# A change to a kernel

A Trainium2 kernel in raw Bass. Each change is traced through the code before it is run; then its result is given, and at the end why.

## The inputs

From the reference program:

~~~python
D_MODEL = 1024
BATCH = 1
SEQ = 256
DEPTH = 2
HEAD_DIM = 64
N_HEADS_TOTAL = D_MODEL // HEAD_DIM
N_SB_HEADS = N_HEADS_TOTAL // 4
DIL_GROUPS = ((128, 1), (512, 4), (2048, 16))
N_DIL_GROUPS = len(DIL_GROUPS)
HEADS_PER_GROUP = (N_HEADS_TOTAL - N_SB_HEADS) // N_DIL_GROUPS
N_DIL_HEADS = HEADS_PER_GROUP * N_DIL_GROUPS
D_DIL = N_DIL_HEADS * HEAD_DIM
D_DIL_OUT = HEADS_PER_GROUP * HEAD_DIM
D_SB = N_SB_HEADS * HEAD_DIM
D_IN = 3 * D_DIL + 3 * D_SB + 2 * D_MODEL
D_FF = 128 * ((8 * D_MODEL // 3 + 127) // 128)
ROPE_THETA = 500000.0
ROPE_DIM = HEAD_DIM // 4
Q_BLOCK = 128
RMS_EPS = 1e-6
ROPE_THETA_2 = 10000.0
NORM_EPS = 1e-6
NEG = -1e30
BRANCH_W = D_MODEL // 2
N_BRANCH = 4
NSA_HEADS = BRANCH_W // HEAD_DIM
NSA_KV = 2
NSA_R = NSA_HEADS // NSA_KV
CMP_LEN = 32
CMP_STRIDE = 16
CMP_HIDDEN = 256
SEL_LEN = 64
SEL_TOPK = 16
NSA_WINDOW = 512
SEL_Q_CHUNK = 32
FORCE_BONUS = 1e3
SWA_HEADS = BRANCH_W // HEAD_DIM
SWA_KV = 2
SWA_R = SWA_HEADS // SWA_KV
def setup_inputs(seed=0):
    out = dict(first_inputs(seed))
    for name, value in second_inputs(seed + 1).items():
        if name != "x":
            out[name + "_2"] = value
    return out
def setup_inputs(seed=0):
    import zlib
    import numpy as np
    out = dict(_drawn_inputs(seed))
    spreads = {}
    factors = {'swa_sinks_2': 5.754, 'conv_b_2': 4.17, 'conv_ln_b_2': 8.0, 'ffn_conv_b_2': 4.95}
    for name, (base, spread) in spreads.items():
        noise = np.random.default_rng([zlib.crc32(name.encode()), seed]).standard_normal(out[name].shape)
        drawn = base * np.exp(spread * noise) if base else spread * noise
        out[name] = jnp.asarray(drawn.astype(out[name].dtype))
    for name, factor in factors.items():
        out[name] = (out[name] * factor).astype(out[name].dtype)
    return out
~~~

## The kernel

This version passes the check below. Parts that the changes do not touch are left out, as marked.

~~~python
import numpy as np
import concourse.bass as bass
from concourse import mybir
from contextlib import ExitStack
F32 = mybir.dt.float32
F32R = mybir.dt.float32r
ALU = mybir.AluOpType
ACT = mybir.ActivationFunctionType
AX = mybir.AxisListType
P = 128
SEQ = 256
TT = SEQ // P
D = 1024
KC = D // P
DH = 64
FF = 2816
DEPTH = 2
EPS = 1e-6
BIG = 1e30
QSCALE = DH ** -0.5
ARENA = 12656
UNIT = 2048
UC = UNIT // KC
RING = 3
PAIRS = FF // UC
HALF = D // 2
# ... lines 27 to 39 left out
SWA_JOBS = NSA_H // 2
# ... lines 41 to 54 left out
BRC = 4
PAR_TILES = (16, 104, 96, 124, 124, 88, 88, 88, 88)
PAR_START = tuple(sum(PAR_TILES[:i]) for i in range(len(PAR_TILES)))
PAR_COLS = sum(PAR_TILES)
C_FFN1, C_MIX, C_FFN2, C_FINAL, C_MIXPRE, C_MIXPOST, C_FFNPRE, C_FFNPOST = 0, 16, 32, 48, 56, 72, 88, 104
C_CONVB, C_LNG, C_LNB, C_POOLS, C_POS = 120, 128, 136, 144, 152
C_CONVW = PAR_START[3]
# ... lines 62 to 68 stand in the diff
JOB_AT = 13
JOBS = SWA_JOBS + NSA_H
# ... lines 71 to 77 left out
BRANCH_ORDER = (2, 3, 1, 0)
FILLS = M2_W1 + NBR * 8
# ... lines 80 to 85 stand in the diff
BLK_STEPS = 8
SC_STEPS, SC_DEN = 4, 7
# ... lines 88 to 90 left out
def col_before(table, e):
    return sum(table[x] for x in COL_NORMS[:e])
# ... lines 93 to 150 left out
    return (np.eye(P, dtype=np.float32), np.ascontiguousarray(c1, np.float32), np.ascontiguousarray(c2, np.float32))
def hybrid_network(nc, A, ident_in, c1_in, c2_in, out):
    with ExitStack() as ctx:
        def sb(name, cols, dt=F32):
            return ctx.enter_context(nc.sbuf_tensor(name, [P, cols], dt))[:, :]
        def sem(name):
            return ctx.enter_context(nc.semaphore(name))
        def sems(name, n):
            return [sem(f"{name}{i}") for i in range(n)]
# ... lines 160 to 162 left out
        raw = view(sb("raw", RING * UNIT), s=RING, n=UNIT)
        whi = view(sb("whi", RING * UNIT, F32R), s=RING, n=UNIT)
        wlo = view(sb("wlo", RING * UNIT, F32R), s=RING, n=UNIT)
# ... lines 166 to 168 left out
        hhi = view(sb("hhi", KC * SEQ, F32R), c=KC, t=SEQ)
        phase(1)
        hlo = view(sb("hlo", KC * SEQ, F32R), c=KC, t=SEQ)
# ... lines 172 to 176 left out
        brhi = view(sb("brhi", 2 * BRC * SEQ, F32R), b=2, c=BRC, t=SEQ)
        phase(5)
        brlo = view(sb("brlo", 2 * BRC * SEQ, F32R), b=2, c=BRC, t=SEQ)
# ... lines 180 to 187 left out
        col_std, col_rec, col_tmp = (sb(n, 4) for n in ("col_std", "col_rec", "col_tmp"))
# ... lines 189 to 191 left out
        ones = sb("ones", P)
        consts = sb("consts", max(C1_N, C2_N))
        zeros = sb("zeros", 512, mybir.dt.bfloat16)
        eps_col = sb("eps_col", 1)
        gates = view(sb("gates", 16 * SEQ), c=16, t=SEQ)
        arena = sb("arena", ARENA)
        ps = ctx.enter_context(nc.psum_tensor("ps", [P, 8, 512], F32))[:, :, :]
        rstd_b = rstd[:, 0:SEQ]
# ... lines 200 to 205 left out
        xtok = view(arena[:, 0:TT * D], t=TT, n=D)
# ... lines 207 to 271 left out
        diag, diag1 = (view(x, t=TT, n=P) for x in (ssum, std[:, 0:SEQ]))
# ... lines 273 to 310 left out
        def bank(b, a=0, n=512):
            return ps[:, b, a:a + n]
        def banks(b, n):
            return ps.rearrange("p b n -> p (b n)")[:, b * 512:b * 512 + n]
        def par_col(c):
            return par[:, bass.ds(c, 1)]
        raw_ready = sems("raw_ready", RING)
# ... lines 318 to 325 stand in the diff
        x_turned, par_turned, par_ready, out_turned, out_copied_0, out_copied_1 = (
# ... lines 327 to 332 stand in the diff
        acc_done = sem("acc_done")
        gate_taken, act_done, scaled_done, up_taken, hid_hi, hid_ready = (
            sem(n) for n in ("gate_taken", "act_done", "scaled_done", "up_taken", "hid_hi", "hid_ready"))
        (unit_taken, rot_done, cos_done, sin_done, rope_done, s_half, s_done, s_taken, min_done, p_done, rec_done, p_normed,
         t_done, pt_taken, pv_done, ob_hi, ob_ready, gate_on, sb_z, sb_abs, sb_exp, sb_ln, sb_step, sb_after, sb_w,
         sb_wm, sb_pv, wp_done, gated, y_done, y_hi, y_ready) = (sem("m1_" + n) for n in (
# ... lines 339 to 341 left out
        (small_in, post_step, pad_zero, conv_first, conv_gate, conv_up,
# ... lines 343 to 346 left out
         pool_hi, pool_lo, gates_on, br_done, gated2, y2_done, y2_hi, y2_ready) = (sem("m2_" + n) for n in (
# ... lines 348 to 367 left out
        OUTPUTS = {1: (1, 0), 3: (1, 2), SWA_JOBS + 3: (1, 0), SWA_JOBS + 7: (1, 2)}
# ... lines 369 to 398 left out
            return f if f < 2 else 5 if f == 2 else (f - 3) % 2
        def bank2_free(f):
# ... lines 401 to 406 stand in the diff
                sp.wait_ge(lo_ready[slot], uses)
                sp.dma_start(raw[:, slot, 0:n].rearrange("p (k c) -> p k c", k=src.shape[1]), src) \
                    .then_inc(raw_ready[slot], 16)
            def block_of(w, l, r0, k, c0, n):
                return w.rearrange("l d c -> (l d) c")[bass.ds(l * w.shape[1] + r0, k * P), bass.ds(c0, n)] \
                    .rearrange("(k p) c -> p k c", p=P)
            def cols(w, l, c0, n=UC):
# ... lines 414 to 416 left out
            def ffn(l, uses, s0, w_gate, up0, w_up, w_down):
# ... lines 418 to 420 left out
                for p in range(1, PAIRS):
                    load(2, UNIT, uses(l, s0) + p - 1, cols(w_gate, l, p * UC))
                    if (l, s0, p) == (0, 0, 1) and uses is uses1:
                        for dst, src in par_loads:
                            sp.dma_start(dst, src).then_inc(par_in, 16)
                        sp.dma_start(consts[:, 0:C1_N], c1_in).then_inc(c1_in_s, 16)
                    load(0, UNIT, uses(l, s0) + p, cols(w_up, l, up0 + p * UC))
                    load(1, UNIT, uses(l, s0) + p, rows(w_down, l, (p - 1) * UC, UC // P))
                load(2, UNIT, uses(l, s0) + PAIRS - 1, rows(w_down, l, (PAIRS - 1) * UC, UC // P))
            def out_proj(l, uses, s, w):
                r = 0
                for k in OUT_CHUNKS:
# ... lines 433 to 442 stand in the diff
                for i in range(M1_PROJ):
                    load((s0 + i) % RING, UNIT, uses1(l, s0 + i), cols(A["w_in"], l, i * UC))
                for i, w in ((M1_PROJ, "w_proj_dil"), (M1_PROJ + 1, "w_proj_sb")):
                    load((s0 + i) % RING, UNIT, uses1(l, s0 + i), rows(A[w], l, 0, UNIT // D))
                out_proj(l, uses1, s0 + M1_OUT, A["w_out"])
                ffn(l, uses1, s0 + M1_END, A["ffn2_w_gate"], 0, A["ffn2_w_up"], A["ffn2_w_down"])
# ... lines 449 to 478 left out
            for n in range(2):
                half = slice(n * D // 2, (n + 1) * D // 2)
                sp.wait_ge(out_copied_1, n + 1)
                sp.dma_start(out[0, P:SEQ, half], otok[:, 1, half]).then_inc(out_s, 16)
            sp.wait_ge(out_s, 16 * 2 * TT)
        @block.tensor
        def _(pe):
# ... lines 486 to 491 left out
            def warm(n):
                for _ in range(n):
                    pe.matmul(bank(0), zeros[:, 0:P], zeros[:, :], start=True, stop=True, skip_group_check=True)
# ... lines 495 to 502 stand in the diff
                        c = k * UC + half * P
                        last = mm3(bank(b, half * SEQ, SEQ), whi[:, slot, c:c + P], wlo[:, slot, c:c + P], hhi[:, k, :],
                                   hlo[:, k, :], k == 0 and half == 0, k == KC - 1)
                    if k == KC - 1:
                        last.then_inc(used[slot], 1)
                for k in range(KC):
                    pe.wait_ge(h_ready, h_base + k + 1)
# ... lines 510 to 543 left out
            def project_tokens(slot, c0, n, width, o):
                for t in range(TT):
                    for k in range(KC):
                        c = k * width + c0
                        tok = slice(t * P, (t + 1) * P)
                        pe.matmul(o[:, t, :], hhi[:, k, tok], whi[:, slot, c:c + n], start=(k == 0), stop=False)
                        pe.matmul(o[:, t, :], hlo[:, k, tok], whi[:, slot, c:c + n], start=False, stop=False)
                        last = pe.matmul(o[:, t, :], hhi[:, k, tok], wlo[:, slot, c:c + n], start=False,
                                         stop=(k == KC - 1))
                return last
# ... lines 554 to 560 stand in the diff
                last.then_inc(stats_done, 1)
            def ffn(uses, f, start, odd, m=None):
                fp = f * PAIRS
# ... lines 564 to 581 left out
                        last.then_inc(used[slot], 1)
                start()
# ... lines 584 to 595 stand in the diff
                pe.wait_ge(hid_ready, fp + PAIRS)
                down(2, uses(0) + PAIRS - 1, 0, False, True)
# ... lines 598 to 605 left out
            def out_proj(uses, s, y_ready, y_before, m=None):
                kc = 0
                for n in OUT_CHUNKS:
# ... lines 609 to 623 left out
                    if not final or m is None:
                        last.then_inc(used[slot], 1)
# ... lines 626 to 635 stand in the diff
                widened(post_event(m), (diag,))
                warm(WARM_POST)
            def pre_start(m, units, hn):
# ... lines 639 to 653 left out
            for t, done in ((0, x_in_0), (1, x_in_1)):
                pe.wait_ge(done, 16)
                for c in range(KC):
                    last = pe.transpose(bank(4 + c // 2, (c % 2) * SEQ + t * P, P), xtok[:, t, c * P:(c + 1) * P], ident)
                    if t == 1:
                        last.then_inc(x_turned, 1)
                if t == 0:
                    n = PAR_TILES[0]
                    pe.wait_ge(gain_in, 16)
# ... lines 663 to 811 left out
            def mixer2(l):
                hn = 3 * DEPTH + 2 * l
# ... lines 814 to 859 left out
                def times_v(j):
                    done = sum(x < j for x in OUTPUTS)
# ... lines 862 to 870 left out
                    first, final = j < SWA_JOBS, j < SWA_JOBS or kind == 1
# ... lines 872 to 1030 left out
            for c in range(KC):
                pe.wait_ge(x_updated, KC * X_EVENTS + c + 1 - KC)
# ... lines 1033 to 1037 left out
        def _(act):
            for t, done in ((0, x_in_0), (1, x_in_1)):
                act.dma_start(xtok[:, t, :], A["x"][0, t * P:(t + 1) * P, :]).then_inc(done, 16)
            act.dma_start(parrow[0:PAR_TILES[0], 0, :], chunks("norm_ffn1")).then_inc(gain_in, 16)
            def split_hi(slot, uses, n=UNIT):
                act.wait_ge(raw_ready[slot], 16 * uses + 16)
                act.wait_ge(used[slot], uses)
# ... lines 1045 to 1051 stand in the diff
            def enter_norm(n, gain):
                for c in range(KC):
                    act.wait_ge(x_updated, KC * n + c + 1)
                    h_high(par_col(gain + c), c)
                    norm_squares(n, c)
            def column_roots(e, src, n=0):
                act.wait_ge(col_sum, col_before(COL_SUMS, e + 1))
                act.activation(col_std[:, n:n + TT], src, ACT.Sqrt, bias=eps_col).then_inc(col_root, 1)
            def keep_wide(e):
                act.wait_ge(col_wide, e + 1)
                act.activation(rstd_b, bank(3, 0, SEQ), ACT.Copy).then_inc(col_kept, 1)
            def column_norm(e, x_event, gain, split):
                for c in range(KC):
                    act.wait_ge(x_updated, KC * x_event + c + 1)
# ... lines 1066 to 1068 left out
                    act.activation(sq[:, c % 4, :], xT[:, c, :], ACT.Square).then_inc(col_sq, 1)
# ... lines 1070 to 1075 left out
            def final_norm(split):
                act.wait_ge(fold_ready, 1)
                column_norm(0, 3 * DEPTH, fold, split)
                column_roots(0, bank(2, 0, 2 * TT).rearrange("p (t n) -> p t n", n=2)[:, :, 0])
                act.wait_ge(col_step, 3)
# ... lines 1081 to 1087 stand in the diff
                if n == 0:
                    first_norm()
# ... lines 1090 to 1096 stand in the diff
                    act.activation(act_out, gate_sb, ACT.Silu).then_inc(act_done, 1)
                def hidden_hi(p, buf):
                    act.wait_ge(up_taken, fp + p + 1)
                    act.activation(hidhi[:, buf, :, :], hidf, ACT.Copy).then_inc(hid_hi, 1)
                activate(0)
                split_hi(0, uses(0) + 1)
                hidden_hi(0, 0)
                for it in range(0, (PAIRS - 1) // 2):
                    for j in range(2):
                        p = it * 2 + (j + 1)
                        split_hi(1, uses(0) + p)
                        activate(p)
                        split_hi(2, uses(0) + p)
                        split_hi(0, uses(0) + p + 1)
                        hidden_hi(p, (j + 1) % 2)
                        if f == 0 and p == PAR_PAIR:
                            turned_par()
# ... lines 1114 to 1144 stand in the diff
                    s = s0 + i + 2
                    n = D if i + 2 in (M1_OUT, M1_OUT + 1) else UNIT
                    split_hi(s % RING, uses1(l, s), n)
                def probabilities(n):
                    pair, t = job1_of(n)
                    act.wait_ge(min_done, l * M1_JOBS + n + 1)
                    for i in range(2):
                        x = s1_of(pair, t)[:, i, :]
                        act.activation(x, x, ACT.Exp, bias=mn1[:, pair, t, i:i + 1], scale=-1.0,
                                       accum_out=den1[:, pair, t, i:i + 1]).then_inc(p_done, 1)
                def normalize(n):
                    pair, t = job1_of(n)
                    act.wait_ge(rec_done, l * M1_JOBS + n + 1)
                    for i in range(2):
                        x = s1_of(pair, t)[:, i, :]
                        act.activation(x, x, ACT.Copy, scale=rec1[:, pair, t, i:i + 1]).then_inc(p_normed, 1)
                def turned(n):
                    act.wait_ge(t_done, l * M1_TURNS + n + 1)
                    if n:
                        act.wait_ge(pv_done, l * M1_TURNS + n)
# ... lines 1165 to 1185 stand in the diff
                    for g in SB_GATES.get(i, ()):
                        gate_unit(l, g)
                    if i == SB_AT + 1:
# ... lines 1189 to 1191 left out
                        act.activation(sb_a, sb_a, ACT.Exp, scale=-1.0).then_inc(sb_exp, 1)
                        act.wait_ge(sb_exp, l + 1)
                        act.activation(sb_a, sb_a, ACT.Ln, bias=1.0).then_inc(sb_ln, 1)
                next_split(M1_PROJ)
                gate_unit(l, M1_PROJ - 1)
                for c in range(KC):
# ... lines 1198 to 1200 left out
                    act.activation(hhi[:, c, :], mixed1[:, c, :], ACT.Copy, scale=0.5).then_inc(y_hi, 1)
                for i in range(M1_PROJ + 2, M1_END):
                    next_split(i)
            def gate_unit(l, i):
                act.wait_ge(unit_taken, l * M1_PROJ + i + 1)
                part = gates[:, 2 * (i - M1_GATE):2 * (i - M1_GATE) + 2, :]
                act.activation(part, part, ACT.Tanh, scale=0.5).then_inc(gate_on, 1)
# ... lines 1208 to 1222 left out
            def ffn_conv(uses, l):
# ... lines 1224 to 1226 left out
                def last_tap(p, w):
                    act.wait_ge((gate_taken, up_taken)[w], fp + p + 1)
                    act.wait_ge(scaled_done, fp + p)
                    for c in range(2):
                        ch = C_FCONV + l * (4 * FCH) + w * (FCH // 2) + p * 2 + c
                        act.activation(conv2[:, w, c, :], pad2[:, w, c, 2:], ACT.Identity, scale=par_col(ch + 2 * FCH),
                                       bias=par_col(ch + 3 * FCH)).then_inc(conv_first, 1)
# ... lines 1234 to 1266 left out
            def mixer2(l):
                def next_split(i):
                    n = {M2_AG: KC * 24, M2_OUT: D, M2_OUT + 1: D}.get(i + 2, UNIT)
                    split_hi((i + 2) % RING, uses2(l, i + 2), n)
                def probabilities(j):
                    n = l * JOBS + j
                    b = j % 2
                    act.wait_ge(mn2_step, mn_steps(l, j + 1))
                    for i in range(2):
                        for t, part in ((0, slice(0, P)), (1, slice(P, 3 * P))):
                            x = s2[:, b, i, part]
                            act.activation(x, x, ACT.Exp, bias=mn2[:, b, t, i:i + 1], scale=-1.0,
                                           accum_out=den2[:, b, t, i:i + 1]).then_inc(p2_done, 1)
                    if j < SWA_JOBS:
                        act.activation(es[:, b, :, :], dsk[:, b, :, :], ACT.Exp).then_inc(p2_done, 1)
                def normalize(j):
                    act.wait_ge(rec2_done, rec_steps(l, j + 1))
                    for i in range(2):
                        for t, part in ((0, slice(0, P)), (1, slice(P, 3 * P))):
                            x = s2[:, j % 2, i, part]
                            act.activation(x, x, ACT.Copy, scale=rec2[:, j % 2, t, i:i + 1]).then_inc(p2_normed, 1)
# ... lines 1288 to 1309 left out
                for i in range(M2_OUT):
# ... lines 1311 to 1344 left out
                    if i == POOL_AT + 1:
                        act.wait_ge(pool_mm, l + 1)
                        for g in range(4):
                            act.activation(brhi[:, 0, g, :], bank(5 + g // 2, (g % 2) * SEQ, SEQ), ACT.Copy,
                                           scale=par_col(C_POOLS + BRC * l + g)).then_inc(pool_hi, 1)
# ... lines 1350 to 1370 left out
                    if i == LN_AT + 5:
                        act.wait_ge(ln_step, l * 3 + 2)
                        for c in range(BRC):
                            act.activation(silu_out[:, c, :], conv_acc[:, c, :], ACT.Silu, scale=par_col(C_LNG + BRC * l + c),
                                           bias=par_col(C_LNB + BRC * l + c)).then_inc(silu_done, 1)
# ... lines 1376 to 1393 left out
            for n in range(2):
                half = slice(n * D // 2, (n + 1) * D // 2)
                act.wait_ge(out_turned, n + 1)
                act.activation(otok[:, 0, half], bank(n), ACT.Copy).then_inc(out_copied_0, 1)
# ... lines 1398 to 1401 left out
        def _(pool):
            pool.memset(zeros, 0.0).then_inc(setup_done, 1)
            pool.memset(ones, 1.0 / D).then_inc(setup_done, 1)
            pool.memset(eps_col, EPS).then_inc(setup_done, 1)
            pool.memset(neg_ones, -1.0).then_inc(setup_done, 1)
            pool.memset(zero_col, 0.0).then_inc(setup_done, 1)
            def sum_squares(n):
                for c in range(1, KC):
                    pool.wait_ge(sq_ready, KC * n + c + 1)
                    if c > 1:
                        pool.wait_ge(ssum_step, n * (KC - 1) + c - 1)
                    pool.tensor_tensor(ssum, sq[:, 0, :] if c == 1 else ssum, sq[:, c % 4, :], ALU.add) \
# ... lines 1414 to 1427 stand in the diff
                ffn(2 * l + 1, 3 * l + 2)
            def zero(dst, done):
                column = zero_col.unsqueeze(2).broadcast_to(dst.shape)
                pool.tensor_tensor(dst, column, column, ALU.add).then_inc(done, 1)
            def ffn_conv(l):
                fp = (2 * DEPTH + l) * PAIRS
                pool.wait_ge(h_ready, KC * (3 * DEPTH + 2 + 2 * l))
# ... lines 1435 to 1441 left out
            def mixer2(l):
                pool.wait_ge(h_ready, KC * (3 * DEPTH + 1 + 2 * l))
# ... lines 1444 to 1450 left out
        def _(dve):
            def split_lo(slot, uses, n=UNIT):
                dve.wait_ge(hi_ready[slot], uses + 1)
                dve.tensor_tensor(wlo[:, slot, 0:n], raw[:, slot, 0:n], whi[:, slot, 0:n].bitcast(F32), ALU.subtract) \
                    .then_inc(lo_ready[slot], 1)
            def h_lo(hn, gain, c):
                dve.wait_ge(h_hi, KC * hn + c + 1)
# ... lines 1458 to 1466 stand in the diff
                else:
                    dve.wait_ge(used[done_slot], done_uses + 1)
                dve.scalar_tensor_tensor(xT[:, c, :], bank(4 + c // 2, (c % 2) * SEQ, SEQ), scale, xT[:, c, :],
                                         ALU.mult, ALU.add).then_inc(x_updated, 1)
            def ffn(uses, f, n):
# ... lines 1472 to 1485 left out
                def hidden_lo(p, buf):
                    dve.wait_ge(hid_hi, fp + p + 1)
                    dve.tensor_tensor(hidlo[:, buf, :, :], hidf.rearrange("p (c t) -> p c t", c=2),
                                      hidhi[:, buf, :, :].bitcast(F32), ALU.subtract).then_inc(hid_ready, 1)
# ... lines 1490 to 1503 left out
            def update_and_norm(a, slot, u, scale, hn, gain):
                for c in range(KC + 1):
                    if c < KC:
                        update(a, slot, u, scale, c)
                    if c >= 1:
                        h_lo(hn, gain, c - 1)
            def gains(at):
                return par[:, at:at + KC]
            def first_norm():
                def take(b):
# ... lines 1514 to 1538 stand in the diff
                return e + (4 if e else 0)
            def widen(rec, dst):
                return dve.scalar_tensor_tensor(dst, ident_two, float(D), rec.unsqueeze(2).broadcast_to([P, TT, P]), ALU.mult, ALU.mult)
            def column_rstd(e, rec):
                dve.wait_ge(col_root, roots_before(e) + 1)
                dve.reciprocal(rec, col_std[:, 0:TT]).then_inc(col_step, 1)
                dve.wait_ge(col_step, steps_before(e) + 1)
                widen(rec, diag).then_inc(col_diag, 1)
            def final_rstd():
                first, second, both = col_rec[:, 0:TT], col_rec[:, TT:2 * TT], rstd[:, SEQ:SEQ + TT]
                dve.wait_ge(col_root, 1)
                dve.reciprocal(first, col_std[:, 0:TT]).then_inc(col_step, 1)
                dve.wait_ge(col_step, 1)
                dve.tensor_tensor(col_tmp[:, 0:TT], bank(2, 0, 2 * TT).rearrange("p (t n) -> p t n", n=2)[:, :, 1], first, ALU.mult).then_inc(col_step, 1)
                dve.wait_ge(col_step, 2)
                dve.tensor_tensor(col_tmp[:, 0:TT], col_tmp[:, 0:TT], first, ALU.mult).then_inc(col_step, 1)
                widen(first, diag1)
                dve.wait_ge(col_root, 2)
                dve.reciprocal(second, col_std[:, TT:2 * TT]).then_inc(col_step, 1)
                dve.wait_ge(col_step, 4)
                dve.tensor_tensor(both, first, second, ALU.mult).then_inc(col_step, 1)
                dve.wait_ge(col_step, 5)
                widen(both, diag).then_inc(col_diag, 1)
                dve.wait_ge(col_kept, 1)
            def final_update(c):
                dve.scalar_tensor_tensor(xT[:, c, :], xT[:, c, :], par_col(C_FINAL + c), bank(3, SEQ, SEQ), ALU.mult, ALU.mult) \
                    .then_inc(x_updated, 1)
# ... lines 1566 to 1570 left out
            def mixer1(l):
                s0 = FFN_UNITS
                def next_split(i):
                    s = s0 + i + 2
                    n = D if i + 2 in (M1_OUT, M1_OUT + 1) else UNIT
                    split_lo(s % RING, uses1(l, s), n)
                def done(i):
                    dve.wait_ge(used[(s0 + i) % RING], uses1(l, s0 + i) + 1)
                def take(i):
                    done(i)
                    out2 = bank(bank1_of(i)).rearrange("p (c t) -> p c t", c=2)
                    if i < M1_V or M1_SBQ <= i <= M1_SBK:
                        c = 2 * i if i < M1_V else 2 * (i - 3)
                        scale = QSCALE if i < M1_K or i == M1_SBQ else 1.0
                        dve.scalar_tensor_tensor(qk[:, c:c + 2, :], out2, scale, rstd_over(2), ALU.mult, ALU.mult) \
                            .then_inc(unit_taken, 1)
                    elif i < M1_GATE:
                        c = (i - M1_V) * UC if i < M1_SBQ else (M1_SBQ - M1_V) * UC
                        dve.tensor_tensor(vtok[:, :, c:c + UC], out2,
                                          rstd[:, SEQ:SEQ + TT].unsqueeze(2).broadcast_to([P, TT, UC]), ALU.mult) \
                            .then_inc(unit_taken, 1)
                    else:
                        c = 2 * (i - M1_GATE)
                        dve.tensor_tensor(gates[:, c:c + 2, :], out2, rstd_over(2), ALU.mult).then_inc(unit_taken, 1)
# ... lines 1595 to 1605 left out
                def softmax(n):
                    pair, t = job1_of(n)
                    x = s1_of(pair, t)
                    if t:
                        src = banks(2, 2 * NG * SEQ).rearrange("p (i n) -> p i n", i=2)
                        mask = mask1.unsqueeze(1).broadcast_to([P, 2, NG * SEQ])
                    else:
                        src = ps[:, 2:4, 0:NG * P]
                        mask = mask0.unsqueeze(1).broadcast_to([P, 2, NG * P])
                    dve.wait_ge(s_done, l * M1_JOBS + n + 1)
                    dve.scalar_tensor_tensor(x, src, -1.0, mask, ALU.mult, ALU.add).then_inc(s_taken, 1)
                    dve.wait_ge(s_taken, l * M1_JOBS + n + 1)
                    dve.tensor_reduce(mn1[:, pair, t, :], x, AX.X, ALU.min).then_inc(min_done, 1)
                def denominators(n):
                    pair, t = job1_of(n)
                    dve.wait_ge(p_done, (l * M1_JOBS + n + 1) * 2)
                    dve.reciprocal(rec1[:, pair, t, :], den1[:, pair, t, :]).then_inc(rec_done, 1)
                def masked(dst, src):
                    for a, m, w in ((0, past0, SEQ), (SBH * SEQ, past1, P)):
                        d, s = (x[:, a:a + SBH * w].rearrange("p (h t) -> p h t", h=SBH) for x in (dst, src))
# ... lines 1626 to 1636 stand in the diff
                        dve.wait_ge(sb_step, l * SB_STEPS + 1)
                        masked(sb_a, sb_b)
                        dve.wait_ge(sb_step, l * SB_STEPS + 3)
                        dve.tensor_tensor(sb_b, banks(2, SBN), sb_b, ALU.subtract).then_inc(sb_step, 1)
# ... lines 1641 to 1654 stand in the diff
                                          brhi[:, 0, 2:4, :].bitcast(F32), ALU.subtract).then_inc(ob_ready, 1)
# ... lines 1656 to 1663 stand in the diff
                def y_lo(c):
                    dve.wait_ge(y_hi, l * KC + c + 1)
                    dve.scalar_tensor_tensor(hlo[:, c, :], mixed1[:, c, :], 0.5, hhi[:, c, :].bitcast(F32), ALU.mult,
                                             ALU.subtract).then_inc(y_ready, 1)
# ... lines 1668 to 1718 left out
            def ffn_conv(uses, l):
# ... lines 1720 to 1724 left out
                def take(p, w, slot, u):
                    dve.wait_ge(used[slot], u + 1)
                    dve.wait_ge(conv_first, (cp + p) * 4)
                    dve.wait_ge((conv_gate, conv_up)[w], (cp + p) * 4)
                    b = 1 if w else gate_bank(p, 2)
                    dve.tensor_tensor(pad2[:, w, :, 2:], bank(b).rearrange("p (c t) -> p c t", c=2), rstd_over(2), ALU.mult) \
                        .then_inc((gate_taken, up_taken)[w], 1)
                def taps(p, w):
                    done = (conv_gate, conv_up)[w]
# ... lines 1734 to 1776 left out
            def mixer2(l):
                two = lambda x: x.rearrange("p (c t) -> p c t", c=2)
                rstd_t = rstd[:, SEQ:SEQ + TT]
                def next_split(i):
                    n = {M2_AG: KC * 24, M2_OUT: D, M2_OUT + 1: D}.get(i + 2, UNIT)
                    split_lo((i + 2) % RING, uses2(l, i + 2), n)
                def done(i):
                    dve.wait_ge(used[i % RING], uses2(l, i) + 1)
                def take(i):
# ... lines 1786 to 1798 left out
                    scale = None
                    if i < M2_CONV:
                        dst, scale = qa[:, 2 * i:2 * i + 2, :], QSCALE
# ... lines 1802 to 1811 left out
                    elif M2_DQ <= i < M2_POOL:
                        c = 2 * (i - M2_DQ)
                        dst, scale = dqr[:, c:c + 2, :], QSCALE
# ... lines 1815 to 1860 left out
                def softmax(j):
                    n = l * JOBS + j
                    b = j % 2
                    dve.wait_ge(s2_done, n + 1)
                    if j >= 2:
                        dve.wait_ge(t2_done, n - 1)
                    dve.scalar_tensor_tensor(s2[:, b, :, :], ps[:, 2:4, 0:3 * P], -1.0, window if j < SWA_JOBS else causal,
                                             ALU.mult, ALU.add).then_inc(s2_taken, 1)
                    dve.wait_ge(s2_taken, n + 1)
                    m = mn_steps(l, j)
                    dve.tensor_reduce(mn2[:, b, 0, :], s2[:, b, :, 0:P], AX.X, ALU.min).then_inc(mn2_step, 1)
                    dve.tensor_reduce(mn2[:, b, 1, :], s2[:, b, :, P:], AX.X, ALU.min).then_inc(mn2_step, 1)
                    if j < SWA_JOBS:
                        dve.wait_ge(sinks_negated, l + 1)
                        sinks = neg_sinks[:, 2 * j:2 * j + 2].unsqueeze(1).broadcast_to([P, TT, 2])
                        dve.wait_ge(mn2_step, m + 2)
                        dve.tensor_tensor(mn2[:, b, :, :], mn2[:, b, :, :], sinks, ALU.min).then_inc(mn2_step, 1)
                        dve.wait_ge(mn2_step, m + 3)
                        dve.tensor_tensor(dsk[:, b, :, :], mn2[:, b, :, :], sinks, ALU.subtract).then_inc(mn2_step, 1)
                def denominators(j):
                    n = l * JOBS + j
                    b = j % 2
                    r = rec_steps(l, j)
                    if j < SWA_JOBS:
                        dve.wait_ge(p2_done, p_steps(l, j + 1))
                        dve.tensor_tensor(den2[:, b, :, :], den2[:, b, :, :], es[:, b, :, :], ALU.add).then_inc(rec2_done, 1)
                        dve.wait_ge(rec2_done, r + 1)
                        dve.reciprocal(rec2[:, b, :, :], den2[:, b, :, :]).then_inc(rec2_done, 1)
                    else:
                        c, kind = job_of(j)
                        dve.wait_ge(p2_done, p_steps(l, j + 1))
                        dve.reciprocal(rec2[:, b, :, :], den2[:, b, :, :]).then_inc(rec2_done, 1)
                        dve.wait_ge(rec2_done, r + 1)
                        gate = ga.rearrange("p t (b h) -> p t b h", b=3)[:, :, 1 + kind, 2 * c:2 * c + 2]
                        dve.tensor_tensor(rec2[:, b, :, :], rec2[:, b, :, :], gate, ALU.mult).then_inc(rec2_done, 1)
# ... lines 1896 to 2108 left out
~~~

## The check

Each version is built for the chip and then run in the instruction-level simulator with its race detector on. The run must end, and the outputs must be finite and agree with the reference within bounds. A version can fail by a data race, a semaphore race, a deadlock, NaN or inf, wrong values, a read of memory that it has not written, or a refusal by the build. The simulator fills memory that was never written with NaN and refuses most reads of bytes that still belong to an earlier tile.

## Change 1, to the kernel above

~~~diff
--- before.py
+++ after.py
@@ -62,7 +62,7 @@
 C_FCONV = PAR_START[5]
 FCH = 2 * FF // P
 SCORES_AT = {7: 0, 8: 1, 9: 2, 10: 3}
-TURNS_AT = {10: 0, 11: 1, 12: 2, 13: 3, 14: 4, 15: 5}
+TURNS_AT = {11: 0, 12: 1, 13: 2, 14: 3, 15: 4, 16: 5}
 M1_JOBS, M1_TURNS = len(SCORES_AT), len(TURNS_AT)
 SB_AT = 13
 SB_GATES = {14: (12, 13), 17: (14, 15, 16), 18: (17,), 19: (18,)}
@@ -80,6 +80,7 @@
 SB_STEPS = 5
 N_SETUP = 5
 ENTER_LAG = 3
+FIRST_LAG = 4
 WARM_START, WARM_ROOT, WARM_POST = 9, 4, 8
 PAR_PAIR = 5
 N_SMALL = 5
@@ -318,8 +319,9 @@
         hi_ready = sems("hi_ready", RING)
         lo_ready = sems("lo_ready", RING)
         used = sems("used", RING)
-        x_in_0, x_in_1, gain_in, first_in, first_hi, first_lo = (
-            sem(n) for n in ("x_in_0", "x_in_1", "gain_in", "first_in", "first_hi", "first_lo"))
+        x_in_0, x_in_1, gain_in, first_hi, first_lo = (
+            sem(n) for n in ("x_in_0", "x_in_1", "gain_in", "first_hi", "first_lo"))
+        first_in = sems("first_in", 3)
         par_in, ident_in_s, c1_in_s, c2_in_s, out_s = (sem(n) for n in ("par_in", "ident_in", "c1_in", "c2_in", "out_s"))
         fold_ready, col_sq, col_sum, col_root, col_step, col_diag, col_wide, col_kept = (
             sem(n) for n in ("fold_ready", "col_sq", "col_sum", "col_root", "col_step", "col_diag", "col_wide", "col_kept"))
@@ -327,6 +329,8 @@
             sem(n) for n in ("x_turned", "par_turned", "par_ready", "out_turned", "out_copied_0", "out_copied_1"))
         setup_done = sem("setup_done")
         x_updated = sem("x_updated")
+        first_sq, first_root, first_rec, first_diag, first_wide, first_kept = (
+            sem(n) for n in ("first_sq", "first_root", "first_rec", "first_diag", "first_wide", "first_kept"))
         h_hi, h_ready = sem("h_hi"), sem("h_ready")
         sq_ready, ssum_step, stats_done, std_done, rstd_ready = (
             sem(n) for n in ("sq_ready", "ssum_step", "stats_done", "std_done", "rstd_ready"))
@@ -401,6 +405,7 @@
             return 0 if f < 3 else f - 2 if f < 5 else f - 1
         def gate_bank(p, odd):
             return odd if p % 2 else 0
+        FIRST_PARTS = ((0, 1, first_in[0]), (1, 2, first_in[1]), (2, KC // 2, first_in[2]))
         @block.sync
         def _(sp):
             def load(slot, n, uses, src):
@@ -433,10 +438,9 @@
                     load(s % RING, k * D, uses(l, s), rows(w, l, r, k))
                     s, r = s + 1, r + k * P
             sp.dma_start(ident, ident_in).then_inc(ident_in_s, 16)
-            for n, done in ((0, first_in), (1, raw_ready[0])):
-                k = KC // 2
-                sp.dma_start(raw[:, 0, n * UNIT // 2:(n + 1) * UNIT // 2].rearrange("p (k c) -> p k c", k=k),
-                             block_of(A["ffn1_w_gate"], 0, n * HALF, k, 0, UC)).then_inc(done, 16)
+            for a, b, done in (*FIRST_PARTS, (KC // 2, KC, raw_ready[0])):
+                sp.dma_start(raw[:, 0, a * UC:b * UC].rearrange("p (k c) -> p k c", k=b - a),
+                             block_of(A["ffn1_w_gate"], 0, a * P, b - a, 0, UC)).then_inc(done, 16)
             for l in range(0, DEPTH):
                 ffn(l, uses1, 0, A["ffn1_w_gate"], 0, A["ffn1_w_up"], A["ffn1_w_down"])
                 s0 = FFN_UNITS
@@ -495,8 +499,8 @@
             def enter(units, h_base, lag, after_k, after, first=False):
                 def chunk(b, k):
                     slot, uses = units[b]
-                    if first and b == 0 and k == 0:
-                        pe.wait_ge(first_lo, 1)
+                    if first and b == 0 and k < KC // 2:
+                        pe.wait_ge(first_lo, sum(a <= k for a, _, _ in FIRST_PARTS))
                     elif k == (KC // 2 if first and b == 0 else 0):
                         unit_ready(slot, uses)
                     for half in range(2):
@@ -554,7 +558,7 @@
             def acc(c):
                 return bank(4 + c // 2, (c % 2) * SEQ, SEQ)
             def norm_stats(n):
-                pe.wait_ge(ssum_step, (n + 1) * (KC - 1))
+                pe.wait_ge(ssum_step, n * (KC - 1))
                 pe.matmul(bank(2, 0, SEQ), ones, ssum, start=True, stop=True)
                 for t in range(TT):
                     last = pe.matmul(bank(2, SEQ + t, 1), ssum[:, t * P:(t + 1) * P], ones[:, 0:1], start=True, stop=True)
@@ -584,12 +588,16 @@
                 for p in range(1, PAIRS):
                     if p >= 2:
                         pe.wait_ge(gate_taken, fp + p - 1)
+                    if f == 0 and p == 1:
+                        pe.wait_ge(first_kept, 1)
                     if f == 0 and p == PAR_PAIR + 2:
                         pe.wait_ge(par_ready, len(PAR_TILES))
                     column_block(2, uses(0) + p - 1, gate_bank(p, odd))
                     pe.wait_ge(up_taken, fp + p)
                     column_block(0, uses(0) + p, 1)
                     pe.wait_ge(hid_ready, fp + p)
+                    if f == 0 and p == 1:
+                        pe.wait_ge(x_updated, KC)
                     if f == 0 and p == PAR_PAIR:
                         turn_par()
                     down(1, uses(0) + p, (p - 1) % 2, p == 1, False)
@@ -626,10 +634,12 @@
                     s, kc = s + 1, kc + n
             def plain_start(units, hn, first=False):
                 if first:
-                    enter(units, KC * hn, KC, lambda k: None, lambda: None, True)
-                    norm_stats(hn)
+                    enter(units, KC * hn, FIRST_LAG, lambda k: None, first_rstd, True)
                 else:
                     enter(units, KC * hn, ENTER_LAG, lambda k: None, lambda: norm_stats(hn))
+            def first_rstd():
+                pe.wait_ge(first_diag, 1)
+                pe.matmul(bank(3, 0, SEQ), ones, diag.rearrange("p t n -> p (t n)"), start=True, stop=True).then_inc(first_wide, 1)
             def post_end(m):
                 post_sums(m, KC // 2 - 1)
                 warm(WARM_ROOT)
@@ -1045,7 +1055,7 @@
                 act.activation(whi[:, slot, 0:n], raw[:, slot, 0:n], ACT.Copy).then_inc(hi_ready[slot], 1)
             def norm_squares(n, c):
                 if c >= 4:
-                    act.wait_ge(ssum_step, n * (KC - 1) + max(1, c - 4))
+                    act.wait_ge(ssum_step, (n - 1) * (KC - 1) + max(1, c - 4))
                 act.activation(sq[:, c % 4, :], xT[:, c, :], ACT.Square).then_inc(sq_ready, 1)
             def h_high(gain, c):
                 act.activation(hhi[:, c, :], xT[:, c, :], ACT.Copy, scale=gain).then_inc(h_hi, 1)
@@ -1081,7 +1091,7 @@
                 act.activation(col_std[:, TT:2 * TT], col_tmp[:, 0:TT], ACT.Sqrt, bias=eps_col).then_inc(col_root, 1)
                 keep_wide(0)
             def norm_std(n):
-                act.wait_ge(stats_done, n + 1)
+                act.wait_ge(stats_done, n)
                 act.activation(std, bank(2, 0, SEQ + TT), ACT.Sqrt, bias=eps_col).then_inc(std_done, 1)
             def ffn(uses, f, n, gain):
                 fp = f * PAIRS
@@ -1090,7 +1100,11 @@
                 else:
                     enter_norm(n, gain)
                 split_hi(2, uses(0))
-                norm_std(n)
+                if n == 0:
+                    act.wait_ge(first_wide, 1)
+                    act.activation(rstd_b, bank(3, 0, SEQ), ACT.Copy).then_inc(first_kept, 1)
+                else:
+                    norm_std(n)
                 def activate(p):
                     act.wait_ge(gate_taken, fp + p + 1)
                     act.wait_ge(scaled_done, fp + p)
@@ -1114,31 +1128,45 @@
                 split_hi(1, uses(0) + PAIRS)
             def first_norm():
                 def high(c):
-                    act.wait_ge(x_updated, c + 1)
-                    h_high(par_col(C_FFN1 + c), c)
+                    act.wait_ge(x_turned, 2 * (c // 2) + 2)
+                    act.activation(hhi[:, c, :], bank(4 + c // 2, (c % 2) * SEQ, SEQ), ACT.Copy, scale=par_col(C_FFN1 + c)) \
+                        .then_inc(h_hi, 1)
+                def first_part(n):
+                    a, b, loaded = FIRST_PARTS[n]
+                    act.wait_ge(loaded, 16)
+                    act.activation(whi[:, 0, a * UC:b * UC], raw[:, 0, a * UC:b * UC], ACT.Copy).then_inc(first_hi, 1)
+                def squares(t):
+                    act.wait_ge((x_in_0, x_in_1)[t], 16)
+                    act.activation(gates[:, 4 * t:4 * t + 4, :].rearrange("p c t -> p (c t)"), xtok[:, t, :], ACT.Square,
+                                   accum_out=col_tmp[:, t:t + 1]).then_inc(first_sq, 1)
+                squares(0)
                 act.wait_ge(par_turned, 1)
                 act.activation(par[:, 0:PAR_TILES[0]], bank(2, 0, PAR_TILES[0]), ACT.Copy).then_inc(par_ready, 1)
                 act.wait_ge(par_ready, 1)
+                first_part(0)
                 high(0)
+                first_part(1)
                 high(1)
-                act.wait_ge(first_in, 16)
-                act.activation(whi[:, 0, 0:UNIT // 2], raw[:, 0, 0:UNIT // 2], ACT.Copy).then_inc(first_hi, 1)
-                for c in range(2, 6):
-                    high(c)
+                first_part(2)
+                high(2)
+                high(3)
                 act.wait_ge(raw_ready[0], 16)
                 act.activation(whi[:, 0, UNIT // 2:], raw[:, 0, UNIT // 2:], ACT.Copy).then_inc(hi_ready[0], 1)
+                high(4)
+                split_hi(1, 0)
+                high(5)
                 high(6)
                 high(7)
-                split_hi(1, 0)
-                for c in range(KC):
-                    norm_squares(0, c)
+                squares(1)
+                act.wait_ge(first_sq, 2)
+                act.activation(col_std[:, 0:TT], col_tmp[:, 0:TT], ACT.Sqrt, scale=1.0 / D, bias=eps_col).then_inc(first_root, 1)
             def turned_par():
                 for i, n in enumerate(PAR_TILES[1:]):
                     act.wait_ge(par_turned, 2 + i // 4)
                     at = PAR_START[i + 1]
                     act.activation(par[:, at:at + n], bank(2 + i // 4, (i % 4) * P, n), ACT.Copy).then_inc(par_ready, 1)
             act.wait_ge(setup_done, N_SETUP)
-            act.activation(col_tmp[:, 2:3], eps_col, ACT.Copy)
+            act.activation(col_tmp[:, 2:3], eps_col, ACT.Sqrt)
             def mixer1(l):
                 s0 = FFN_UNITS
                 def next_split(i):
@@ -1165,21 +1193,21 @@
                     act.activation(pt1, ps[:, 5:7, 0:3 * P], ACT.Copy).then_inc(pt_taken, 1)
                 enter_norm(3 * l + 1, C_MIX + KC * l)
                 for i in range(M1_PROJ):
-                    if i - 2 in SCORES_AT:
-                        normalize(SCORES_AT[i - 2])
+                    next_split(i)
+                    if i == 0:
+                        norm_std(3 * l + 1)
                     if i - 1 in TURNS_AT:
                         turned(TURNS_AT[i - 1])
-                    if i == SB_AT + 4:
+                    if i - 3 in SCORES_AT:
+                        normalize(SCORES_AT[i - 3])
+                    if i == SB_AT + 5:
                         act.wait_ge(pv_done, (l + 1) * M1_TURNS)
                         act.activation(brhi[:, 0, 0:2, :], bank(7), ACT.Copy).then_inc(ob_hi, 1)
                     if i == SB_AT + 6:
                         act.wait_ge(sb_pv, l + 1)
                         act.activation(brhi[:, 0, 2:4, :], bank(5), ACT.Copy).then_inc(ob_hi, 1)
-                    next_split(i)
-                    if i == 0:
-                        norm_std(3 * l + 1)
-                    if i - 1 in SCORES_AT:
-                        probabilities(SCORES_AT[i - 1])
+                    if i - 2 in SCORES_AT:
+                        probabilities(SCORES_AT[i - 2])
                     if i == SB_AT + 4:
                         act.wait_ge(sb_step, l * SB_STEPS + 5)
                         act.activation(sb_b, sb_b, ACT.Exp).then_inc(sb_w, 1)
@@ -1414,14 +1442,17 @@
                         .then_inc(ssum_step, 1)
             def ffn(f, n):
                 fp = f * PAIRS
-                sum_squares(n)
+                if n:
+                    sum_squares(n - 1)
+                else:
+                    pool.wait_ge(first_kept, 1)
                 for p in range(0, PAIRS):
                     pool.wait_ge(act_done, fp + p + 1)
                     pool.wait_ge(up_taken, fp + p)
                     pool.tensor_tensor(scaled.rearrange("p (c t) -> p c t", c=2), act_out.rearrange("p (c t) -> p c t", c=2),
                                        rstd_over(2), ALU.mult).then_inc(scaled_done, 1)
             def mixer1(l):
-                sum_squares(3 * l + 1)
+                sum_squares(3 * l)
             for l in range(0, DEPTH):
                 ffn(2 * l, 3 * l)
                 mixer1(l)
@@ -1458,9 +1489,12 @@
                 dve.scalar_tensor_tensor(hlo[:, c, :], xT[:, c, :], gain[:, c:c + 1], hhi[:, c, :].bitcast(F32),
                                          ALU.mult, ALU.subtract).then_inc(h_ready, 1)
             def norm_rstd(n):
-                dve.wait_ge(std_done, n + 1)
+                if n == 0:
+                    dve.wait_ge(first_kept, 1)
+                    return
+                dve.wait_ge(std_done, n)
                 dve.reciprocal(rstd, std).then_inc(rstd_ready, 1)
-                dve.wait_ge(rstd_ready, n + 1)
+                dve.wait_ge(rstd_ready, n)
             def update(a, done_slot, done_uses, scale, c):
                 if c < KC - 2:
                     dve.wait_ge(acc_done, a * (KC // 2 - 1) + c // 2 + 1)
@@ -1514,25 +1548,36 @@
                     dve.wait_ge(x_turned, 2 * b + 2)
                     dve.tensor_copy(xT[:, 2 * b:2 * b + 2, :], bank(4 + b).rearrange("p (c t) -> p c t", c=2)).then_inc(x_updated, 2)
                 def low(c):
-                    h_lo(0, gains(C_FFN1), c)
-                take(0)
-                take(1)
+                    dve.wait_ge(h_hi, 2 * (c // 2) + 2)
+                    dve.scalar_tensor_tensor(hlo[:, c, :], bank(4 + c // 2, (c % 2) * SEQ, SEQ), par_col(C_FFN1 + c),
+                                             hhi[:, c, :].bitcast(F32), ALU.mult, ALU.subtract).then_inc(h_ready, 1)
+                def first_part(n):
+                    a, b, _ = FIRST_PARTS[n]
+                    x = slice(a * UC, b * UC)
+                    dve.wait_ge(first_hi, n + 1)
+                    dve.tensor_tensor(wlo[:, 0, x], raw[:, 0, x], whi[:, 0, x].bitcast(F32), ALU.subtract).then_inc(first_lo, 1)
                 dve.wait_ge(par_ready, 1)
+                first_part(0)
                 low(0)
+                first_part(1)
                 low(1)
-                dve.wait_ge(first_hi, 1)
-                h = UNIT // 2
-                dve.tensor_tensor(wlo[:, 0, 0:h], raw[:, 0, 0:h], whi[:, 0, 0:h].bitcast(F32), ALU.subtract).then_inc(first_lo, 1)
-                take(2)
+                first_part(2)
                 low(2)
                 low(3)
-                take(3)
-                low(4)
+                h = UNIT // 2
                 dve.wait_ge(hi_ready[0], 1)
                 dve.tensor_tensor(wlo[:, 0, h:], raw[:, 0, h:], whi[:, 0, h:].bitcast(F32), ALU.subtract).then_inc(lo_ready[0], 1)
-                for c in range(5, KC):
-                    low(c)
+                low(4)
                 split_lo(1, 0)
+                low(5)
+                low(6)
+                low(7)
+                dve.wait_ge(first_root, 1)
+                dve.reciprocal(col_rec[:, 0:TT], col_std[:, 0:TT]).then_inc(first_rec, 1)
+                dve.wait_ge(first_rec, 1)
+                widen(col_rec[:, 0:TT], diag).then_inc(first_diag, 1)
+                for b in range(KC // 2):
+                    take(b)
             def roots_before(e):
                 return e + (1 if e else 0)
             def steps_before(e):
@@ -1626,11 +1671,13 @@
                         dve.tensor_tensor(d, s, m, ALU.mult).then_inc(sb_step, 1)
                 dve.wait_ge(c1_in_s, 16)
                 for i in range(M1_PROJ):
+                    if i - 3 in SCORES_AT:
+                        denominators(SCORES_AT[i - 3])
+                    if i - 1 in SCORES_AT:
+                        softmax(SCORES_AT[i - 1])
                     next_split(i)
                     if i == 0:
                         norm_rstd(3 * l + 1)
-                    if i - 1 in SCORES_AT:
-                        softmax(SCORES_AT[i - 1])
                     if i == SB_AT + 2:
                         dve.wait_ge(sb_ln, l + 1)
                         dve.scalar_tensor_tensor(sb_b, banks(2, SBN), 0.0, sb_a, ALU.max, ALU.add).then_inc(sb_step, 1)
@@ -1641,14 +1688,14 @@
                     if i == SB_AT + 4:
                         dve.wait_ge(sb_after, l + 1)
                         dve.tensor_tensor(sb_b, banks(2, SBN), sb_b, ALU.add).then_inc(sb_step, 1)
-                        dve.wait_ge(ob_hi, 2 * l + 1)
-                        dve.tensor_tensor(brlo[:, 0, 0:2, :], bank(7).rearrange("p (c t) -> p c t", c=2),
-                                          brhi[:, 0, 0:2, :].bitcast(F32), ALU.subtract).then_inc(ob_ready, 1)
                     if i == SB_AT + 5:
                         dve.wait_ge(sb_w, l + 1)
                         for a, m, w in ((0, past0, SEQ), (SBH * SEQ, past1, P)):
                             x = sb_b[:, a:a + SBH * w].rearrange("p (h t) -> p h t", h=SBH)
                             dve.tensor_tensor(x, x, m, ALU.mult).then_inc(sb_wm, 1)
+                        dve.wait_ge(ob_hi, 2 * l + 1)
+                        dve.tensor_tensor(brlo[:, 0, 0:2, :], bank(7).rearrange("p (c t) -> p c t", c=2),
+                                          brhi[:, 0, 0:2, :].bitcast(F32), ALU.subtract).then_inc(ob_ready, 1)
                     if i == SB_AT + 6:
                         dve.wait_ge(ob_hi, 2 * l + 2)
                         dve.tensor_tensor(brlo[:, 0, 2:4, :], bank(5).rearrange("p (c t) -> p c t", c=2),
@@ -1656,8 +1703,6 @@
                     take(i)
                     if 1 <= i <= M1_V:
                         rope(i - 1)
-                    if i - 1 in SCORES_AT:
-                        denominators(SCORES_AT[i - 1])
                 next_split(M1_PROJ)
                 dve.wait_ge(gate_on, (l + 1) * (M1_PROJ - M1_GATE))
                 tmp = m1["ropes"].rearrange("p (c t) -> p c t", c=2)
~~~

### Trace

**Step 1. Hunks in order.**
- `TURNS_AT` moves from 10..15 to 11..16; `M1_TURNS` stays 6. `FIRST_LAG = 4` is added.
- `first_in` becomes three semaphores. Six `first_*` semaphores are added. `FIRST_PARTS` cuts raw slot 0 into chunks 0, 1 and 2..3, with chunks 4..7 on `raw_ready[0]`.
- PE: `chunk` waits on `first_lo`; the `norm_stats` count drops by one event; the p == 1 trip gains waits on `first_kept` and `x_updated`; `first_rstd` writes bank 3.
- ACT: `norm_squares` and `norm_std` counts drop by one event. `first_norm` reads banks 4-7 and `xtok`, and writes `gates`, `col_tmp`, `col_std`. The warm-up activation becomes Sqrt.
- ACT `mixer1`: splits come first, then `turned`, `normalize` at lag 3, `probabilities` at lag 2; `ob_hi` moves to SB_AT + 5.
- Pool: `sum_squares` is renumbered, and n = 0 waits on `first_kept`.
- DVE: `norm_rstd` is renumbered; `first_norm` reads PSUM and copies `xT` last; in `mixer1`, `denominators` moves to lag 3, and both it and `softmax` precede the split; the `brlo` write moves to SB_AT + 5.

**Step 2. Do the weight parts cover slot 0?** UC = 2048/8 = 256. The parts are columns 0:256, 256:512, 512:1024 and 1024:2048, from rows `a * P` with b - a = 1, 1, 2, 4 blocks. Each completion has its own semaphore, so no wait can be met by another DMA's increments. PE waits `sum(a <= k ...)`: k=0 gives 1, k=1 gives 2, k=2 and k=3 give 3; k=4 takes `unit_ready`. DVE increments `first_lo` after `dve.wait_ge(first_hi, n + 1)`, so both `whi` and `wlo` are written. SP reloads slot 0 after `lo_ready[0]` = 1, which follows all four DVE reads in a FIFO queue. Coverage is complete.

**Step 3. Do ACT and DVE meet in a PSUM bank?** `high(c)` waits `x_turned >= 2*(c//2)+2`: c=0 and c=1 need 2, c=7 needs 8. The t=1 transposes increment in c order, so PE has left bank 4 + c//2. `low(c)` waits `h_hi >= 2*(c//2)+2`, so both ACT reads of that bank are over before DVE reads it: c=0 needs 2, c=7 needs 8. ACT does not return to those banks in this function. The Trainium skill counts read against read as a collision, and this pairing avoids it. `low` has one PSUM tensor input, `hhi` from SBUF and a pointer scalar, which is legal.

**Step 4. Can PE overwrite x in banks 4-7 before `take`?** `take(b)` is now DVE's last act in `first_norm`, adding 2 four times. The first accumulating `down(1, ...)` is at p=1, behind `pe.wait_ge(x_updated, KC)`, that is 8. The banks shown for earlier PE work are 0, 1 and 3. Closed for the printed writes.

**Step 5. Is the new rstd right and its memory written?** `squares(t)` waits the DMA of its half and sums 1024 squares into `col_tmp[:, t]`; `gates[:, 4t:4t+4]` is 1024 columns, matching. After `first_sq` = 2, Sqrt takes `scale=1.0 / D` and the eps bias. DVE takes the reciprocal, waits `first_rec`, and widens to identity × D × rec; against `ones` = 1/D the matmul gives rec per token on all partitions. `diag` is `ssum`, and no Pool sum touches it until `sq_ready` grows, which comes after ACT passed `first_wide`. `ones` is ordered for PE through ACT's `setup_done` wait, `first_root` and `first_diag`. The identity was needed by the PE transposes behind `par_turned`, so it has landed before DVE gets `first_root`.

**Step 6. Who reads rstd or reuses bank 3?** ACT copies bank 3 to `rstd_b` and sets `first_kept`. DVE's `norm_rstd(0)` and Pool both wait for it. PE waits for it at p=1, before the odd gate bank. The token columns rstd[:, SEQ:] stay unset, but `rstd_over(2)` belongs to the wide form; the first printed token-column use is in `mixer1`, after a full reciprocal.

**Step 7. Is `xtok` still intact at `squares(1)`?** It lies in `arena`, and its life grows. ACT's FFN writes to `arena` wait for `gate_taken`; DVE's follow `first_kept`; Pool's follow `act_done`. The parameter DMA goes out early behind `lo_ready[2] >= 0`, as before, so it had to be disjoint from `xtok` already. Mixer writes to `gates` follow the same chain. No overlap appears.

**Step 8. Renumbered counts.** For n=1, Pool waits `sq_ready` at c + 1 (2..8) and steps `ssum_step` 1..7; PE waits 7; `stats_done`, `std_done` and `rstd_ready` are 1. For n=5: `sq_ready` 40, `ssum_step` 35, the others 5. ACT's buffer guard at n=1, c=7 waits 3, and sq[3] was read by step 3. `x_updated`, `h_hi` and `h_ready` still gain 8 for event 0. Consumers in left-out lines, such as lines 1066 to 1068, cannot be checked.

**Step 9. Start-up cycle?** PE in `enter` needs `h_ready`, `first_lo`, `lo_ready[0]` and `lo_ready[1]`; with lag 4, the second unit begins near k=4, and DVE gives `lo_ready[1]` after `low(4)`. ACT and DVE wait for no PE result in this stretch after `x_turned` and `par_turned`. `first_rstd` waits `first_diag`, which needs ACT and DVE only. No cycle closes.

**Step 10. Mixer schedule.** Job n is scored at 7 + n, softmaxed by DVE at 8 + n, exponentiated by ACT at 9 + n, inverted by DVE at 10 + n, and normalized by ACT at 10 + n. Job 0: 7, 8, 9, 10, 10; turn 0 is at 11. Job 3 normalizes at ACT 13, and turn 5 is at 16. Can a split placed first jam ACT? `next_split(i)` reuses the slot of unit i - 1, so it needs PE to have finished that unit only. `turned(0)` on ACT 12 precedes `normalize(2)`, but jobs 0 and 1 are normalized by then. DVE's `denominators` at trip 10 needs ACT trip 9, which needs DVE trip 8: acyclic. PE's order in lines 663 to 811 is not printed.

**Step 11. Does the late turn 5 meet the stick-breaking output in bank 5?** `turned(5)` reads banks 5 and 6 on ACT at trip 17. In the same trip, later, ACT issues the Exp that sets `sb_w`; DVE waits it at trip 18 before `sb_wm`, which feeds the product into bank 5. FIFO completion on ACT therefore orders the read before that write. The bank 7 copy waits `pv_done` at 18, and DVE reads bank 7 only after `ob_hi`. At DVE 18 `sb_wm` comes ahead of the `ob_hi` wait, so PE is not starved of it.

**Step 12. Weighing.** No printed line yields a fault. The riskiest new access is PSUM banks 4-7 serving as the source of x for both engines until late; it is closed by `act.wait_ge(x_turned, 2 * (c // 2) + 2)`, `dve.wait_ge(h_hi, 2 * (c // 2) + 2)` and `pe.wait_ge(x_updated, KC)`. What remains open is the unseen PE mixer order and unseen users of the renumbered counts, where a hang would be the first thing met. The forecast is a pass.

Verdict before the run: it passes the check (chance of passing: 82 in 100).

### Result

The version passed the check. It also gave the right result on a Trainium2 chip.

## Why change 1 passed

A near version failed with a data race:

~~~text
PsumBankConflict: PSUM bank conflict (core 0): Activation READ(ps) and the earlier PE WRITE(ps) both use PSUM bank 4, partitions 0-31, and nothing orders them: the earlier instruction is PE instruction #20 and engine Activation is only synchronized with PE instructions through #19.
Prior Instruction I-803 :  PE Matmult out=[dt.float32@ps_set+2432:[[4096, 128], [1, 128]]] in=[dt.float32@ident_set:[[128, 128], [1, 128]], dt.float32@arena_set+1152:[[12656, 128], [1, 128]]] start_tensor_calc=True stop_tensor_calc=True is_transpose=True tile_size=(128, 128) tile_position=(0, 0)  update:S[x_turned]++1
[cut]
~~~

From that version to this one:

~~~diff
--- before.py
+++ after.py
@@ -589,4 +589,6 @@
                     if p >= 2:
                         pe.wait_ge(gate_taken, fp + p - 1)
+                    if f == 0 and p == 1:
+                        pe.wait_ge(first_kept, 1)
                     if f == 0 and p == PAR_PAIR + 2:
                         pe.wait_ge(par_ready, len(PAR_TILES))
@@ -597,6 +599,4 @@
                     if f == 0 and p == 1:
                         pe.wait_ge(x_updated, KC)
-                    if f == 0 and p == 2:
-                        pe.wait_ge(first_kept, 1)
                     if f == 0 and p == PAR_PAIR:
                         turn_par()
@@ -1129,5 +1129,5 @@
             def first_norm():
                 def high(c):
-                    act.wait_ge(x_turned, c + 1)
+                    act.wait_ge(x_turned, 2 * (c // 2) + 2)
                     act.activation(hhi[:, c, :], bank(4 + c // 2, (c % 2) * SEQ, SEQ), ACT.Copy, scale=par_col(C_FFN1 + c)) \
                         .then_inc(h_hi, 1)
@@ -1549,5 +1549,5 @@
                     dve.tensor_copy(xT[:, 2 * b:2 * b + 2, :], bank(4 + b).rearrange("p (c t) -> p c t", c=2)).then_inc(x_updated, 2)
                 def low(c):
-                    dve.wait_ge(h_hi, c + 1)
+                    dve.wait_ge(h_hi, 2 * (c // 2) + 2)
                     dve.scalar_tensor_tensor(hlo[:, c, :], bank(4 + c // 2, (c % 2) * SEQ, SEQ), par_col(C_FFN1 + c),
                                              hhi[:, c, :].bitcast(F32), ALU.mult, ALU.subtract).then_inc(h_ready, 1)
~~~

The change makes ACT and DVE take x straight from PSUM banks 4 to 7 while PE has only just filled them. Two chunks share a bank, `bank(4 + c // 2, (c % 2) * SEQ, SEQ)`, so a chunk count is too small a guard. The Trainium skill's PSUM page gives the rule: two engines must not use one bank and quadrant at once, reads against reads included.

In the near version `high(0)` waited `x_turned` for 0 + 1 = 1. The message names PE #20 writing `ps_set+2432`. That is 4·512 + 256 + 128: bank 4, chunk 1, t = 1. Its source `arena_set+1152` is 1024 + 128, the same chunk. ACT was ordered only through #19, so its read of chunk 0 could meet that write in bank 4. The part of the message shown does not print the ACT instruction, but `high(0)` is the only ACT read of bank 4 in `first_norm` that waited for less than 2.

In this version `2 * (c // 2) + 2` makes chunks 0 and 1 both wait for 2, when PE has left bank 4. The same form in `low` makes DVE wait until both ACT reads of a bank have completed. With `c + 1`, `low(0)` could read bank 4 beside `high(1)`; that pair was not run to its own message. The diff also moves `pe.wait_ge(first_kept, 1)` from p == 2 to p == 1; that wait guards ACT's read of bank 3, not bank 4, and no message for it is shown. `pe.wait_ge(x_updated, KC)` then holds PE's first accumulation until all four `take` copies are done.

The trace in hindsight. The forecast was right. Step 3 decided it: it worked out the `x_turned` counts 2 and 8 and the `h_hi` counts 2 and 8, and cited read against read as a collision, which are two of the three differences between this version and the near one; step 6 noted the third, PE's wait on `first_kept` at p=1. Step 8 left lines 1066 to 1068 unchecked, step 10 the PE mixer order in lines 663 to 811, and step 7 rested on the unprinted place of the parameter DMA. The passing check shows no fault from these in the simulator, and the chip run gave the right result; neither turns the unseen lines into a proof.

To carry over. When a change lets another engine read PSUM directly, count each wait up to the last access by the other engine in that whole bank and quadrant, not up to the chunk being read, and do so for two readers as well.
